# A change to a kernel

A Trainium2 kernel in Tile. Each change is traced through the code before it is run; then its result is given, and at the end why.

## The inputs

From the reference program:

~~~python
D_MODEL = 1024
BATCH = 1
SEQ = 256
DEPTH = 1
GLA_HEADS = 4
GLA_DK = D_MODEL // 2
GLA_DV = D_MODEL
GLA_DKH = GLA_DK // GLA_HEADS
GLA_DVH = GLA_DV // GLA_HEADS
GATE_RANK = 16
GATE_TAU = 16.0
CHUNK = 64
CONV_DIM = D_MODEL
CONV_WIDTH = 3
IN_SIZES = (GLA_DK, GLA_DK, GLA_DV, GATE_RANK, GLA_DV, CONV_DIM, CONV_DIM, CONV_DIM, D_MODEL, D_MODEL)
IN_COLS = sum(IN_SIZES)
IN_SPLITS = tuple(int(s) for s in np.cumsum(IN_SIZES)[:-1])
N_GROUPS = 8
EXPERTS_PER_GROUP = 8
N_EXPERTS = N_GROUPS * EXPERTS_PER_GROUP
TOP_K = 2
D_EXPERT = D_MODEL // 2
MOE_BLOCK = 256
EPS = 1e-6
kernel_name = "hybrid_gla_shortconv_hiermoe_adaln"
_drawn_inputs = setup_inputs
def setup_inputs(seed: int = 0) -> dict:
    key = jax.random.key(seed)
    ks = jax.random.split(key, 24)
    D, L = D_MODEL, DEPTH
    def nrm(k, shape, scale):
        return jax.random.normal(k, shape, jnp.float32) * scale
    return {
        "x": nrm(ks[0], (BATCH, SEQ, D), 1.0),
        "c": nrm(ks[1], (BATCH, D), 1.0),
        "mod_w": nrm(ks[2], (L, D, 6 * D), 0.5 * D ** -0.5),
        "mod_b": nrm(ks[3], (L, 6 * D), 0.02),
        "norm1_g": 1.0 + nrm(ks[4], (L, D), 0.02),
        "w_in": nrm(ks[5], (L, D, IN_COLS), D ** -0.5),
        "gate_w2": nrm(ks[6], (L, GATE_RANK, GLA_DK), GATE_RANK ** -0.5),
        "gate_b": nrm(ks[7], (L, GLA_DK), 0.1),
        "gla_norm_g": 1.0 + nrm(ks[8], (L, GLA_DV), 0.02),
        "conv_w": nrm(ks[9], (L, CONV_WIDTH, CONV_DIM), CONV_WIDTH ** -0.5),
        "w_gla_out": nrm(ks[10], (L, GLA_DV, D), GLA_DV ** -0.5),
        "w_conv_out": nrm(ks[11], (L, CONV_DIM, D), CONV_DIM ** -0.5),
        "w_out": nrm(ks[12], (L, D, D), D ** -0.5),
        "norm2_g": 1.0 + nrm(ks[13], (L, D), 0.02),
        "router_group_w": nrm(ks[14], (L, D, N_GROUPS), D ** -0.5),
        "router_group_b": nrm(ks[15], (L, N_GROUPS), 0.01),
        "router_expert_w": nrm(ks[16], (L, D, N_EXPERTS), D ** -0.5),
        "router_expert_b": nrm(ks[17], (L, N_EXPERTS), 0.01),
        "expert_w1": nrm(ks[18], (L, N_EXPERTS, D, D_EXPERT), D ** -0.5),
        "expert_w3": nrm(ks[19], (L, N_EXPERTS, D, D_EXPERT), D ** -0.5),
        "expert_w2": nrm(ks[20], (L, N_EXPERTS, D_EXPERT, D), D_EXPERT ** -0.5),
        "final_norm_g": 1.0 + nrm(ks[21], (D,), 0.02),
    }
def setup_inputs(seed=0):
    import zlib
    import numpy as np
    out = dict(_drawn_inputs(seed))
    spreads = {}
    factors = {'norm1_g': 5.977,
     'gate_w2': 3.72,
     'gate_b': 8.0,
     'gla_norm_g': 64.0,
     'norm2_g': 24.999,
     'router_group_b': 64.0,
     'router_expert_b': 64.0,
     'final_norm_g': 7.704}
    for name, (base, spread) in spreads.items():
        noise = np.random.default_rng([zlib.crc32(name.encode()), seed]).standard_normal(out[name].shape)
        drawn = base * np.exp(spread * noise) if base else spread * noise
        out[name] = __import__('jax').numpy.asarray(drawn.astype(out[name].dtype))
    for name, factor in factors.items():
        out[name] = (out[name] * factor).astype(out[name].dtype)
    return out
~~~

## The kernel

This version passes the check below. Parts that the changes do not touch are left out, as marked.

~~~python
from contextlib import ExitStack
import concourse.bass as bass
import concourse.tile as tile
from concourse import mybir
from concourse._compat import with_exitstack
F32 = mybir.dt.float32
F32R = mybir.dt.float32r
BF = mybir.dt.bfloat16
I32 = mybir.dt.int32
U32 = mybir.dt.uint32
AF = mybir.ActivationFunctionType
OP = mybir.AluOpType
AX = mybir.AxisListType
D = 1024
KT = 8
TOK = 256
TT = 2
H = 4
NE = 64
CAP = 32
EPG = 4
NGRP = NE // EPG
NU = 12
NOV = 15
# ... lines 25 to 30 stand in the diff
LA = 5
SPLIT = ("T6", "T7", "T3")
EPS = 1e-6
CB, CN1, CN2, CGG, CCW, CGB, NCOL = 0, 48, 56, 64, 72, 96, 100
class Stream:
    def __init__(self, nc, pool, ring, blocks, units):
        self.nc, self.pool, self.ring, self.blocks, self.units = nc, pool, ring, blocks, units
        self.nb, self.at, self.last = 0, {}, {}
        self.tiles, self.tags, self.n = {}, {}, 0
    def bfree(self, i):
        if self.nb < len(self.blocks):
            key, src = self.blocks[self.nb]
            self.nb += 1
# ... lines 44 to 61 left out
    def free(self, tag):
        if self.n == len(self.units):
            return
        key, pieces = self.units[self.n]
        self.n += 1
        t = self.slot(tag)
        self.tiles[key], self.tags[key] = t, tag
        for dst, src in pieces:
            self.nc.sync.dma_start(dst(t), src)
    def done(self, key, keep=False):
        tag = self.tags.pop(key)
        del self.tiles[key]
        if not keep:
            self.free(tag)
        return tag
@with_exitstack
def trunk_kernel(ctx: ExitStack, tc: tile.TileContext, xT: bass.AP, c: bass.AP, modw: bass.AP,
                 cols: bass.AP, win: bass.AP, wgd: bass.AP, gw2: bass.AP, wr: bass.AP,
                 rb: bass.AP, fg: bass.AP, ew: bass.AP, out: bass.AP):
    nc = tc.nc
    V, S, T, G = nc.vector, nc.scalar, nc.tensor, nc.gpsimd
    sm = ctx.enter_context(tc.tile_pool(name="sm", bufs=1))
    big = ctx.enter_context(tc.tile_pool(name="big", bufs=1))
    pm = ctx.enter_context(tc.tile_pool(name="pm", bufs=1, space=bass.MemoryType.PSUM))
    pz_cm = tc.tile_pool(name="pz", bufs=1, space=bass.MemoryType.PSUM)
    pz = pz_cm.__enter__()
    ctx.enter_context(tc.manual_schedule())
    rot = {"m": 0, "z": 0}
    mring = [0, 1, 2, 3]
    def mt(*shape):
        i = mring[rot["m"] % len(mring)]
        rot["m"] += 1
        return pm.tile([128, *(shape or (512,))], F32, name="m", tag=f"M{i}")
    def zt(*shape):
        i = rot["z"] % 4
        rot["z"] += 1
        return pz.tile([128, *(shape or (2, TOK))], F32, name="z", tag=f"Z{i}")
    def bcast_rows(ap, n):
# ... lines 100 to 112 stand in the diff
    for n, b in enumerate(MODS):
        mod_at.setdefault(b, []).append((4 + n // 4, n % 4))
    blocks = []
# ... lines 116 to 123 stand in the diff
        for m, i in mod_at.get(j - LA, ()):
            blocks.append((("m", m, i), modw[m, :, 1024 * i:1024 * i + 1024]))
    units = []
    last = NGRP - 1
    for g in range(NGRP):
        for u in range(NU):
            if g < last or u < KT:
                units.append((("e", g, u), [(lambda t: t, ew[g, u])]))
                continue
            c0, cw, fs = LASTW[u - KT]
            pieces = []
            for n, f in enumerate(fs):
                src = ew[g, KT + f].rearrange("p (j d) -> p j d", j=EPG)[:, :, c0:c0 + cw]
                pieces.append((lambda t, n=n, w=EPG * cw: t[:, n * w:n * w + w].rearrange("p (j d) -> p j d", j=EPG),
                               src))
            units.append((("e", g, u), pieces))
    ring = big.tile([128, NB, 1024], F32, name="ring", tag="R")
    st = Stream(nc, big, ring, blocks, units)
    def unit(*u):
        return st.tiles[u].rearrange("p (b k) -> p b k", b=4)
    xt = big.tile([128, 4, 1024], F32, name="xt", tag="T5")
    cB, scr = xt[:, 2], xt[:, 3]
# ... lines 146 to 154 stand in the diff
    wgt = e11[:, 1024:1280].rearrange("p (k r) -> p k r", k=KT)
    gw2t = e11[:, 1536:2048]
    gdt = e11[:, 2048:2304]
    jp = e11[:, 2304:2432].bitcast(I32)
    gt2 = sm.tile([128, 1024], F32, name="gt")
    wrt = gt2[:, 0:576].rearrange("p (k e) -> p k e", k=KT)
    rbt = gt2[:, 576:648]
# ... lines 162 to 169 stand in the diff
    ident = sm.tile([128, 128], F32, name="ident")
    V.tensor_scalar(ident, jp, 0.0, None, op0=OP.is_equal)
    cmask = sm.tile([128, 128], I32, name="cmask")
    V.tensor_scalar(cmask, jp, 0.0, None, op0=OP.is_ge)
# ... lines 174 to 181 stand in the diff
    G.iota(iog, pattern=[[128, NGRP + 4]], base=0, channel_multiplier=0,
           allow_small_or_imprecise_dtypes=True)
    G.memset(smask, 1.0)
    G.memset(smask.rearrange("p (c t) -> p c t", t=64)[:, :, 0:1], 0.0)
    P1 = sm.tile([128, 2, TT, 128], F32, name="P1")
    G.memset(P1, 0.0)
    for h in range(H):
        G.memset(P1[32 * h:32 * h + 1, h // 2, h % 2], 1.0)
    scr2 = sm.tile([128, 256], F32, name="scr2")
    modc = sm.tile([128, 48], F32, name="modc")
    dum = sm.tile([128, 1], F32, name="dum")
    def mod_blk(i, b):
        V.scalar_tensor_tensor(scr, st.block("m", i, b), 1.0, cB, op0=OP.mult, op1=OP.mult,
                               accum_out=modc[:, 4 * i + b:4 * i + b + 1])
        st.bdone("m", i, b)
    def mod_add(i):
        s = slice(4 * i, 4 * i + 4)
        V.tensor_add(modc[:, s], modc[:, s], colt[:, CB + 4 * i:CB + 4 * i + 4])
    t8 = big.tile([128, 2, 2048], F32, name="t8", tag="T8")
    xnt, hf = (t8[:, i].rearrange("p (k t) -> p k t", k=KT) for i in range(2))
    A1 = sm.tile([128, KT], F32, name="A1")
    hhl = big.tile([128, 2, KT, TOK], F32R, name="hhl", tag="T4")
    hl = (hhl[:, 0], hhl[:, 1])
# ... lines 205 to 211 stand in the diff
            mod_blk(2 * i, b)
            mod_blk(2 * i + 1, b)
        S.activation(A1[:, k:k + 1], modc[:, 8 * i + b:8 * i + b + 1], AF.Identity,
                     scale=colt[:, CN1 + k:CN1 + k + 1], bias=b1[:, k:k + 1])
        sh = modc[:, 8 * i + 4 + b:8 * i + 5 + b]
        S.activation(sh, sh, AF.Identity, bias=colt[:, CB + 8 * i + 4 + b:CB + 8 * i + 5 + b])
        S.activation(hf[:, k], xnt[:, k], AF.Identity, scale=A1[:, k:k + 1], bias=sh)
        S.copy(hl[0][:, k], hf[:, k])
    def h_lo(k):
        V.tensor_sub(hl[1][:, k], hf[:, k], hl[0][:, k].bitcast(F32))
    for i in range(2):
        ps = mt()
        T.matmul(ps, onesf[0:1, :], crow[:, 512 * i:512 * i + 512], start=True, stop=True)
        S.activation(cB[:, 512 * i:512 * i + 512], ps, AF.Silu)
# ... lines 226 to 251 stand in the diff
        return p % 3 if p <= XS else (p - XS - 1) % 2
    def sp(b):
        return spt[sp_slot(b)][:, b % 2]
    def split_h(b):
        if b >= len(items):
            return
        kind, n, i = items[b]
        S.copy(sp(b)[:, 0], st.block("w", n, i))
    def split_l(b):
        if b >= len(items):
            return
        kind, n, i = items[b]
        t = sp(b)
        V.tensor_sub(t[:, 1], st.block("w", n, i), t[:, 0].bitcast(F32))
        st.bdone("w", n, i)
    PASSES = ((0, 0), (0, 1), (1, 0))
    def mm_blk(b, ps, rhs, k0=0, k1=KT, clear=True):
        t = sp(b).rearrange("p s (k m) -> p s k m", k=KT)
        for k in range(k0, k1):
# ... lines 271 to 284 stand in the diff
            for n, (ws, rs) in enumerate(PASSES):
                for hh in range(2):
                    T.matmul(pv[tt][hh], hl[rs][:, kk, 128 * tt:128 * tt + 128],
                             t[:, ws, 512 * hh:512 * hh + 512],
# ... lines 289 to 304 stand in the diff
    def late_loads():
        S.dma_start(wrt, wr)
        S.dma_start(rbt, bcast_rows(rb, 72))
    L = {}
    t9 = big.tile([128, 4, 1024], F32, name="t9", tag="T9")
    gb = big.tile([128, 4, H, TOK], F32, name="gb", tag="T10")
    la, bb, eb, enb = (t9[:, i].rearrange("p (h t) -> p h t", h=H) for i in range(4))
    L["sr"], L["osq"] = (t9[:, 2 * i:2 * i + 2].rearrange("p a (k t) -> p (a k) t", t=TOK) for i in range(2))
    L["v"] = t8[:, 0].rearrange("p (t d) -> p t d", t=2)
    L["o"] = hf
    ekb, qt, kt_, ks = (gb[:, i] for i in range(4))
    decay = sm.tile([128, H, 4], F32, name="decay")
    b4 = bb.rearrange("p h (c t) -> p (h c) t", t=64)
    def gate0():
        ps = zt(512)
        for k in range(KT):
            j = k % 4
            T.matmul(ps[32 * j:32 * j + 32, :TOK], wgt[:, k], hf[:, k], start=(k < 4), stop=(k >= 4))
        L["pg"] = ps
    def gate0b():
        S.copy(gdt, L["pg"][:, :TOK])
    def gate1(i):
        ps = zt()
        for j in range(2):
# ... lines 329 to 334 stand in the diff
    def gate_min():
        for h in range(H):
            S.activation(la[:, h], L["pg", h // 2][:, h % 2], AF.Relu, bias=ngb[:, h:h + 1], scale=-1.0)
    def gate2():
        S.activation(bb, bb, AF.Exp, scale=-1.0)
    def gate3():
        S.activation(bb, bb, AF.Ln, bias=onec)
    def gate4():
        V.tensor_add(la, la, bb)
        V.tensor_tensor_scan(fl(bb), smask, fl(la), 0.0, op0=OP.mult, op1=OP.add)
    def gate5():
        S.activation(eb, bb, AF.Exp, scale=-1.0 / 16)
    def gate6():
        V.tensor_sub(ekb.rearrange("p h (c t) -> p (h c) t", t=64),
                     b4[:, :, 63:64].to_broadcast([128, 16, 64]), b4)
    def gate7():
        V.tensor_copy(decay, eb.rearrange("p h (c t) -> p h c t", t=64)[:, :, :, 63])
    def gate8():
        S.activation(enb, bb, AF.Exp, scale=1.0 / 16)
        S.activation(ekb, ekb, AF.Exp, scale=-1.0 / 16)
    def gla_setup():
        g2 = big.tile([128, 4, 1024], F32, name="gc", tag="T11")
        L["kst"] = g2[:, 0].rearrange("p (t d) -> p t d", t=2)
        L["at"] = g2[:, 1].rearrange("p (t h i) -> p t h i", t=2, h=H)
        for ch, i in ((1, 2), (2, 3), (3, 0)):
            L["S", ch] = g2[:, i].rearrange("p (h d) -> p h d", h=H)
        G.memset(g2[:, 1], 0.0)
    def gla_kst():
        L["pk"] = []
        for tt in range(TT):
            ps = mt(H, 128)
            for h in range(H):
                T.transpose(ps[:, h], ks[:, h, 128 * tt:128 * tt + 128], ident)
            L["pk"].append(ps)
    def gla_kst2():
        for tt in range(TT):
            S.copy(L["kst"][:, tt], fl(L["pk"][tt]))
    def gla_attn():
        L["pa"] = []
        for tt in range(TT):
            s = slice(128 * tt, 128 * tt + 128)
            ps = mt(H, 128)
            for h in range(H):
                T.matmul(ps[:, h], kt_[:, h, s], qt[:, h, s], start=True, stop=True)
            L["pa"].append(ps)
    def gla_attn2(tt):
        V.copy_predicated(L["at"][:, tt], cmask[:, None, :].to_broadcast([128, H, 128]), L["pa"][tt])
    def gla_state(*chs):
        for ch in chs:
            L["ps", ch] = [mt(2, 256) for _ in range(2)]
        for h in range(H):
            for ch in chs:
                tt, r = ch // 2, slice(64 * (ch % 2), 64 * (ch % 2) + 64)
                T.matmul(L["ps", ch][h // 2][:, h % 2], L["kst"][r, tt, 128 * h:128 * h + 128],
                         L["v"][r, tt, 256 * h:256 * h + 256], start=True, stop=True)
    def gla_state2(ch):
        new = L["S", ch + 1]
        for h in range(H):
            if ch == 0:
                S.copy(new[:, h], L["ps", ch][h // 2][:, h % 2])
            else:
                V.scalar_tensor_tensor(new[:, h], L["S", ch][:, h], decay[:, h, ch:ch + 1],
                                       L["ps", ch][h // 2][:, h % 2], op0=OP.mult, op1=OP.add)
    def gla_o(h):
        ps = mt(2, TOK)
        vt = L["v"]
        for a in range(2):
            f = 256 * h + 128 * a
            for tt in range(TT):
                s = slice(128 * tt, 128 * tt + 128)
                T.matmul(ps[:, a, s], vt[:, tt, f:f + 128], L["at"][:, tt, h],
                         start=(a == 0 and tt == 0), stop=False, skip_group_check=True)
            for ch in range(1, 4):
                s = slice(64 * ch, 64 * ch + 64)
                T.matmul(ps[:, a, s], L["S", ch][:, h, 128 * a:128 * a + 128], qt[:, h, s],
                         start=False, stop=(a == 1 and ch == 3), skip_group_check=True)
        L["po", h] = ps
    def gla_o2(h):
        S.copy(L["o"][:, 2 * h:2 * h + 2], L["po", h])
        S.activation(L["osq"][:, 2 * h:2 * h + 2], L["po", h], AF.Square)
    def gla_ss():
        ps = mt()
        for a in range(2):
            for h in range(H):
                T.matmul(ps[32 * h:32 * h + 32, :TOK], onesf[:, :32], L["osq"][:, 2 * h + a],
                         start=(a == 0), stop=(a == 1))
        L["pr"] = ps
    def gla_ss2():
        S.activation(scr2, L["pr"][:, :TOK], AF.Sqrt, bias=epsc, scale=1.0 / 256)
    def gla_ss3():
        V.reciprocal(scr2, scr2)
    def gla_ss4():
        L["rso"] = []
        for h in range(H):
            if h % 2 == 0:
                L["rso"].append(mt(2, TOK))
            T.matmul(L["rso"][h // 2][:, h % 2], P1[:, h // 2, h % 2], scr2, start=True, stop=True)
    def o_norm(h):
        oT = L["o"]
        o = oT[:, 2 * h:2 * h + 2]
        V.tensor_mul(o, o, L["rso"][h // 2][:, h % 2:h % 2 + 1].to_broadcast([128, 2, TOK]))
        for k in (2 * h, 2 * h + 1):
            V.scalar_tensor_tensor(oT[:, k], oT[:, k], colt[:, CGG + k:CGG + k + 1], L["sr"][:, k],
                                   op0=OP.mult, op1=OP.mult)
    def put_h(dst, x, s):
        S.copy(dst[:, 0, s], x)
    def put_l(dst, x, s):
# ... lines 442 to 455 stand in the diff
                                       t[:, d:], op0=OP.mult, op1=OP.add)
    todo = {}
    def at(i, f, *a):
        todo.setdefault(i, []).append((f, a))
    def first(i, f, *a):
# ... lines 461 to 512 stand in the diff
            if i == 3:
                at(b, mod_add, m)
    A2 = sm.tile([128, KT], F32, name="A2")
    B2 = modc[:, 24:32]
    rconst = sm.tile([128, 72], F32, name="rconst")
    ssq = sm.tile([128, TT, 5], F32, name="ssq")
    r8 = xt[:, 2:4].rearrange("p a b -> p (a b)")
    def pre_router():
        V.scalar_tensor_tensor(A2, modc[:, 32:40], 1.0, colt[:, CN2:CN2 + 8], op0=OP.add, op1=OP.mult)
        ps = mt()
        for k in range(KT):
            T.matmul(ps[:, :72], B2[:, k:k + 1].to_broadcast([128, 128]), wrt[:, k],
                     start=(k == 0), stop=(k == KT - 1))
        V.tensor_add(rconst, ps[:, :72], rbt)
        V.tensor_mul(wrt, wrt, A2[:, :, None].to_broadcast([128, KT, 72]))
        S.activation(dum, epsc, AF.Sqrt)
    at(74, pre_router)
    def x1_out(k, ps):
        V.scalar_tensor_tensor(xres[:, k], ps, modc[:, 16 + k:17 + k], xres[:, k], op0=OP.mult, op1=OP.add)
    def x1_logits(k, pt):
        for tt in range(TT):
            s = slice(128 * tt, 128 * tt + 128)
            T.transpose(pt(tt), xres[:, k, s], ident)
            T.matmul(L["pl"][:, tt, :72], xres[:, k, s], wrt[:, k], start=(k == 0 and tt == 0),
                     stop=(k == 7), skip_group_check=True)
    def x1_stats(q):
        pt = mt(TT, 2, 128)
        for j in range(2):
            x1_logits(2 * q + j, lambda tt: pt[:, tt, j])
        for tt in range(TT):
            S.activation(scr2, fl(pt[:, tt]), AF.Square, accum_out=ssq[:, tt, q:q + 1])
        acc4 = L["acc"].rearrange("p t (q d) -> p t q d", q=4)
        S.copy(acc4[:, :, q], pt.rearrange("p t j d -> p t (j d)"))
    def x1_stat(k):
        pt = [mt(128) for _ in range(TT)]
        x1_logits(k, lambda tt: pt[tt])
        c = slice(128 * k, 128 * k + 128)
        V.tensor_copy(L["acc"][:, 1, c], pt[1])
        S.activation(scr2[:, 0:128], pt[0], AF.Square, accum_out=ssq[:, 0, k - 3:k - 2])
        V.scalar_tensor_tensor(scr2[:, 128:256], L["acc"][:, 1, c], 1.0, L["acc"][:, 1, c], op0=OP.mult, op1=OP.mult,
                               accum_out=ssq[:, 1, k - 3:k - 2])
        S.copy(L["acc"][:, 0, c], pt[0])
# ... lines 555 to 564 stand in the diff
                                   op0=OP.mult, op1=OP.mult)
    def k_evac(j):
        s = slice(2 * j, 2 * j + 2)
        V.tensor_mul(ks[:, s], pk[j], ekb[:, s])
        V.tensor_mul(kt_[:, s], pk[j], enb[:, s])
# ... lines 570 to 585 stand in the diff
                (V.tensor_copy if tt else S.copy)(L["v"][:, tt, 512 * hh:512 * hh + 512], pv[tt][hh])
# ... lines 587 to 593 stand in the diff
            at(b + 1, x1_stat, 4 + i)
            return
        half = int(n[1:])
        q = 2 * half + i // 2
        s = slice(2 * q, 2 * q + 2)
        if i % 2 == 0:
            return
# ... lines 601 to 611 stand in the diff
            pre(b + 4, b_evac, q, ps)
            at(b + 5, b_high, q)
            at(b + 6, b_low, q)
        elif kind in "ag":
            if kind == "a" and q == 0:
                L["sg"] = big.tile([128, 2, KT, TOK], F32, name="sg", tag="T8")
            S.activation(L["sg"][:, 0 if kind == "a" else 1, s], ps, AF.Sigmoid)
# ... lines 619 to 625 stand in the diff
            y, t = L["sg"][:, 0, s], L["sg"][:, 1, s]
            V.tensor_mul(t, t, ps)
            V.tensor_add(y, y, t)
            put_h(L["yhl"], y, s)
            if q < 3:
                at(b + 1, put_l, L["yhl"], y, s)
            else:
                put_l(L["yhl"], y, s)
                at(b, st.free, "T9")
                at(b + 2, o_setup)
        elif kind == "O":
# ... lines 637 to 639 left out
    def o_setup():
        wk = big.tile([128, 2, TT, D], F32, name="wk", tag="T8")
        L["acc"], L["h2"] = wk[:, 0], wk[:, 1]
        L["pl"] = mt(2, 128)
        mring.remove((rot["m"] - 1) % 4)
        rot["m"] = 0
    def run(b):
        for f, a in todo.pop(b, []):
            f(*a)
    pend = None
    nb = len(items)
    for b in range(LA):
# ... lines 652 to 669 stand in the diff
            evac(b, *pend)
        run((b, "pre"))
# ... lines 672 to 681 stand in the diff
            if n == "O0" and i == 0:
                mm_blk(b, ps[:, 0], rhs, 0, 6)
                mm_blk(b + 1, ps[:, 1], rhs, 0, 6, clear=False)
                mm_blk(b, ps[:, 0], rhs, 6, 8)
            elif n == "O0" and i == 1:
                mm_blk(b, ps[:, 1], rhs, 6, 8)
            elif n == "O1" and i >= 2:
# ... lines 689 to 691 left out
        pend = (kind, n, i, ps)
        if b % 2 and all(sp_slot(a) != sp_slot(b) for a in range(b + 1, nb)):
            st.free(SPLIT[sp_slot(b)])
    st.free("T4")
    evac(nb, *pend)
    run(nb)
    run(nb + 1)
    acc, h2 = L["acc"], L["h2"]
    assert not todo
    rs = sm.tile([128, 4], F32, name="rs")
    pl = L["pl"]
    V.tensor_reduce(rs[:, 2:4], ssq, axis=AX.X, op=OP.add)
    S.activation(rs[:, 0:2], rs[:, 2:4], AF.Sqrt, bias=epsc, scale=1.0 / D)
    V.reciprocal(rs[:, 0:2], rs[:, 0:2])
# ... lines 706 to 729 left out
    osum = sm.tile([128, 2, 64], BF, name="osum")
    def keep_warm(n):
        for _ in range(n):
            T.matmul(warm, ident, xres[:, 0:2].rearrange("p k t -> p (k t)"), start=True, stop=True)
    warm = zt(512)
    rank = sm.tile([128, 2, 2], F32, name="rank")
    dst = sm.tile([128, 2, 2], F32, name="dst")
    dov = sm.tile([128, 2, 2], F32, name="dov")
    wt = sm.tile([128, 2, 2], F32, name="wt")
    dg = sm.tile([128, 4, NGRP], F32, name="dg")
    dgo = sm.tile([128, 4, 4], F32, name="dgo")
    ebi = sm.tile([128, 3, 16], I32, name="ebi")
    for tt in range(TT):
        V.scalar_tensor_tensor(lg[:, tt], pl[:, tt, :72], rs[:, tt:tt + 1], rconst, op0=OP.mult, op1=OP.add)
    for tt in range(TT):
        V.max(gm[:, tt], lg[:, tt, :8])
    for tt in range(TT):
        V.max_index(gi[:, tt], gm[:, tt], lg[:, tt, :8])
    for tt in range(TT):
        S.activation(h2[:, tt], acc[:, tt], AF.Copy, scale=rs[:, tt:tt + 1])
    V.tensor_tensor(off8, io[:, None, :8].to_broadcast([128, 2, 8]), gi[:, :, 0:1].to_broadcast([128, 2, 8]),
                    op=OP.not_equal)
    V.scalar_tensor_tensor(lm.rearrange("p t (g e) -> p t g e", g=8), off8[:, :, :, None].to_broadcast([128, 2, 8, 8]),
                           -3.0e38, lg[:, :, 8:72].rearrange("p t (g e) -> p t g e", g=8), op0=OP.mult, op1=OP.add)
    for tt in range(TT):
        V.max(em[:, tt], lm[:, tt])
    for tt in range(TT):
        V.max_index(ei[:, tt], em[:, tt], lm[:, tt])
    V.tensor_tensor(OO, io[:, None, None, :64].to_broadcast([128, 2, 2, 64]),
                    ei[:, :, 0:2, None].to_broadcast([128, 2, 2, 64]), op=OP.is_equal)
# ... lines 760 to 762 left out
    pc = mt(4, 64)
    T.matmul(pc[:, 0], tri, osum[:, 0], start=True, stop=True)
    T.matmul(pc[:, 1], tri, osum[:, 1], start=True, stop=False)
    T.matmul(pc[:, 1], onesb, osum[:, 0], start=False, stop=True)
    T.matmul(pc[:, 2], onesb, osum[:, 0], start=True, stop=False)
    T.matmul(pc[:, 2], onesb, osum[:, 1], start=False, stop=True)
    keep_warm(WARM[1])
    for tt in range(TT):
# ... lines 771 to 774 left out
    V.tensor_scalar(big8, rank, float(CAP), 8192.0, op0=OP.is_ge, op1=OP.mult)
    V.tensor_add(dst, dst, big8)
    S.copy(cnt, pc[:, 2])
    pz_cm.__exit__(None, None, None)
    pa = ctx.enter_context(tc.tile_pool(name="pa", bufs=2, space=bass.MemoryType.PSUM))
    mring[:] = [(mring[0] + i) % 4 for i in range(4)]
    rot["m"] = 0
    def weights():
        V.tensor_scalar(nm[:, :, 0], gm[:, :, 0], -1.0, None, op0=OP.mult)
        V.tensor_scalar(nm[:, :, 1], em[:, :, 0], -1.0, None, op0=OP.mult)
        for tt in range(TT):
            S.activation(ex[:, 0:8], lg[:, tt, :8], AF.Exp, bias=nm[:, tt, 0:1], accum_out=zz[:, tt, 0:1])
            S.activation(ex, lm[:, tt], AF.Exp, bias=nm[:, tt, 1:2], accum_out=zz[:, tt, 1:2])
            S.activation(pw[:, tt], em[:, tt, 0:2], AF.Exp, bias=nm[:, tt, 1:2])
        V.reciprocal(zz, zz)
        for tt in range(TT):
            V.tensor_scalar(pw[:, tt], pw[:, tt], zz[:, tt, 1:2], None, op0=OP.mult)
        V.tensor_add(rs[:, 2:4], pw[:, :, 0], pw[:, :, 1])
        V.reciprocal(rs[:, 2:4], rs[:, 2:4])
        for tt in range(TT):
            V.tensor_scalar(wt[:, tt], pw[:, tt], rs[:, 2 + tt:3 + tt], zz[:, tt, 0:1], op0=OP.mult, op1=OP.mult)
    def overflow_tables():
        V.tensor_scalar(xb, cnt, float(CAP), None, op0=OP.is_gt)
        for m in range(2, 8):
            V.scalar_tensor_tensor(xb, cnt, float(CAP * m), xb, op0=OP.is_gt, op1=OP.add)
        V.tensor_tensor_scan(incl, onesf[:, :64], xb, 0.0, op0=OP.mult, op1=OP.add)
        V.tensor_sub(excl, incl, xb)
        for k, ot in enumerate((O1, O2)):
# ... lines 803 to 805 left out
        V.scalar_tensor_tensor(dov, ovs, float(CAP), rank, op0=OP.mult, op1=OP.add)
        V.tensor_scalar(big8, rank, float(CAP), 8192.0, op0=OP.is_lt, op1=OP.mult)
        V.scalar_tensor_tensor(dov, dov, -float(CAP), big8, op0=OP.add, op1=OP.add)
        V.tensor_sub(dgo, dov.rearrange("p t k -> p (t k)")[:, :, None].to_broadcast([128, 4, 4]),
                     iog[:, None, 0:4].to_broadcast([128, 4, 4]))
        cmp = gt2[:, 0:NOV * 64].rearrange("p (b e) -> p b e", b=NOV)
        V.tensor_tensor(cmp, incl[:, None, :].to_broadcast([128, NOV, 64]),
                        io[:, :NOV, None].to_broadcast([128, NOV, 64]), op=OP.is_le)
        V.memset(ebi, 0)
        ef = fl(pr)[:, 0:NOV]
        V.tensor_reduce(ef, cmp, axis=AX.X, op=OP.add)
# ... lines 817 to 820 left out
    Pm = sm.tile([128, TT, 128], F32, name="Pm")
# ... lines 822 to 828 left out
    def gather_part(xg, i):
        ps = mt(2, 128)
        for j in range(2):
            for tt in range(TT):
                f = 256 * i + 128 * j
                T.matmul(ps[:, j], h2[:, tt, f:f + 128], Pm[:, tt], start=(tt == 0), stop=(tt == 1))
        for j in range(2):
            k = 2 * i + j
            if i % 2 == 0:
                S.activation(xg[:, k], ps[:, j], AF.Identity, bias=B2[:, k:k + 1], scale=A2[:, k:k + 1])
# ... lines 839 to 845 left out
        for tt in range(TT):
# ... lines 847 to 849 left out
        ps = mt(TT, 128)
        for tt in range(TT):
# ... lines 852 to 871 left out
    def evac_y(ps, c0=0, c1=D):
        V.tensor_mul(X["y"][:, c0:c1], ps[:, c0:c1], X["g2r"][:, c0:c1])
    def combine(key, c0=0, c1=D):
        pwt = X["w", key]
        for c in range(c0, c1, 512):
            w = min(512, c1 - c)
            s = slice(c, c + w)
            for tt in range(TT):
                ps = mt()
                T.matmul(ps[:, :w], pwt[:, tt], X["y"][:, s], start=True, stop=True)
                V.tensor_add(acc[:, tt, s], acc[:, tt, s], ps[:, :w])
    for tt in range(TT):
        V.tensor_scalar(P1[:, 0, tt], io, dst[:, tt, 0:1], None, op0=OP.is_equal)
    for tt in range(TT):
        V.scalar_tensor_tensor(Pm[:, tt], io, dst[:, tt, 1:2], P1[:, 0, tt], op0=OP.is_equal, op1=OP.add)
    X["xg"] = [xt[:, i].rearrange("p (k s) -> p k s", k=KT) for i in range(2)]
    X["y"], X["g2r"] = xt[:, 2], xt[:, 3]
    X[0] = X["xg"][0]
    def after_start():
        V.tensor_sub(dg, dst.rearrange("p t k -> p (t k)")[:, :, None].to_broadcast([128, 4, NGRP]),
                     iog[:, None, 0:NGRP].to_broadcast([128, 4, NGRP]))
        for tt in range(TT):
# ... lines 894 to 896 left out
        S.activation(dum, epsc, AF.Silu)
    def after_start2():
        slot_weights(0)
        for hh in range(2):
            p = mt(4, 128)
            for k in range(4):
                cc = 40 + 4 * hh + k
                T.transpose(p[:, k], modc[:, cc:cc + 1].to_broadcast([128, 128]), ident)
            S.copy(X["g2r"][:, 512 * hh:512 * hh + 512], fl(p))
    def overflow(tag):
        n = nc.values_load(ebi[0:1, 0, 15:16], min_val=0, max_val=NOV)
        rows = ew.rearrange("g u p (j d) -> (g u p) j d", j=EPG)
        with tc.If(n > 0):
            for og in range(4):
                with tc.If(n > 4 * og):
                    nb = min(4, NOV - 4 * og)
                    regs = []
                    for j in range(nb):
                        b = 4 * og + j
                        regs.append((G.value_load(ebi[0:1, 1, b:b + 1], min_val=0, max_val=NGRP - 1),
                                     G.value_load(ebi[0:1, 2, b:b + 1], min_val=0, max_val=EPG - 1)))
                    def load(u):
                        t = st.slot(tag).rearrange("p (j d) -> p j d", j=EPG)
                        for j in range(EPG):
                            hi, lo = regs[min(j, nb - 1)]
                            G.dma_start(t[:, j:j + 1], rows[bass.ds(hi * (NU * 128) + u * 128, 128),
                                                                 bass.ds(lo, 1)])
# ... lines 924 to 927 left out
                    ps = pa.tile([128, D], F32, name="a")
                    for u in range(KT):
                        l1_unit(ps, "o", u, load(u))
                    act(ps)
                    ps = pa.tile([128, D], F32, name="a")
                    for f in range(4):
                        l2_unit(ps, f, load(KT + f))
# ... lines 935 to 939 left out
    for g in range(NGRP):
        if g == OVG:
            combine(g - 1)
            held = st.done(("e", g - 1, NU - 1), keep=True)
# ... lines 944 to 947 left out
            st.free(held)
        ps = pa.tile([128, D], F32, name="a")
        for u in range(KT):
# ... lines 951 to 953 left out
            st.done(("e", g, u))
# ... lines 955 to 964 left out
        if g == last:
            S.dma_start(fgr, bcast_rows(fg, D))
        act(ps)
        ps = pa.tile([128, D], F32, name="a")
        if g < last:
            for f in range(4):
                l2_unit(ps, f, unit("e", g, KT + f))
                if not (g + 1 == OVG and f == 3):
                    st.done(("e", g, KT + f))
            evac_y(ps)
    S.activation(dum, epsc, AF.Sqrt)
    def last_mm(u):
        c0, cw, fs = LASTW[u]
        w = st.tiles["e", last, KT + u].rearrange("p (n j d) -> p n j d", n=len(fs), j=EPG)
        for n, f in enumerate(fs):
            for j in range(EPG):
                T.matmul(ps[32 * j:32 * j + 32, c0:c0 + cw], gT[:, f, 32 * j:32 * j + 32], w[:, n, j],
                         start=(f == 0), stop=(f == 3))
    def last_part(n, c0, c1, tail=False):
        evac_y(ps, c0, c1)
        combine(last, c0, c1)
        for tt in range(TT):
            a = acc[:, tt, c0:c1]
            if tail and tt == 1:
                V.scalar_tensor_tensor(sq[:, c0:c1], a, 1.0, a, op0=OP.mult, op1=OP.mult,
                                       accum_out=ssq[:, tt, n:n + 1])
            else:
                S.activation(sq[:, c0:c1], a, AF.Square, accum_out=ssq[:, tt, n:n + 1])
    def last_weigh(c0, c1):
        V.tensor_mul(acc[:, :, c0:c1], acc[:, :, c0:c1], fgr[:, None, c0:c1].to_broadcast([128, TT, c1 - c0]))
# ... lines 995 to 1002 left out
    last_part(2, 768, D, True)
    V.tensor_reduce(rs[:, 2:4], ssq[:, :, 0:3], axis=AX.X, op=OP.add)
    S.activation(rs[:, 0:2], rs[:, 2:4], AF.Sqrt, bias=epsc, scale=1.0 / D)
    last_weigh(768, D)
    V.reciprocal(rs[:, 0:2], rs[:, 0:2])
    for hh in range(2):
        s = slice(512 * hh, 512 * hh + 512)
        V.tensor_scalar(acc[:, 0, s], acc[:, 0, s], rs[:, 0:1], None, op0=OP.mult)
        nc.sync.dma_start(out[0:128, s], acc[:, 0, s])
        S.activation(acc[:, 1, s], acc[:, 1, s], AF.Copy, scale=rs[:, 1:2])
        S.dma_start(out[128:256, s], acc[:, 1, s])
_INS = ["xT", "c", "modw", "cols", "win", "wgd", "gw2", "wr", "rb", "fg", "ew"]
def layouts(inp):
    import numpy as np
    a = {k: np.asarray(v) for k, v in inp.items()}
    def col(v):
        return v.reshape(-1, 128).T
    def fm(w):
        return w.reshape(KT, 128, 4, 128).transpose(1, 2, 0, 3).reshape(128, 4096)
    units = [(1, 0), (0, 0), (1, 1), (0, 1)] + [(ch, i) for ch in (2, 3, 4, 5) for i in range(2)]
    mw = a["mod_w"][0].reshape(D, 6, 2, 4, 128).transpose(1, 2, 4, 3, 0)
    mods = [mw[u].reshape(128, 4096) for u in units]
    modw = np.stack(mods)
    mb = a["mod_b"][0].reshape(6, 2, 512)
    mb = np.concatenate([mb[u] for u in units])
    cols = np.concatenate([col(mb), col(a["norm1_g"][0]), col(a["norm2_g"][0]), col(a["gla_norm_g"][0]),
                           col(a["conv_w"][0]), col(a["gate_b"][0])], axis=1)
# ... lines 1030 to 1036 stand in the diff
    for n in ("w_gla_out", "w_conv_out", "w_out"):
        win += [fm(a[n][0][:, 512 * i:512 * i + 512]) for i in range(2)]
    w13 = np.concatenate([a["expert_w1"][0], a["expert_w3"][0]], axis=2).reshape(NGRP, EPG, KT, 128, 1024)
    w2 = a["expert_w2"][0].reshape(NGRP, EPG, 4, 128, 1024)
    ew = np.concatenate([w13, w2], axis=2).transpose(0, 2, 3, 1, 4).reshape(NGRP, NU, 128, 4096)
    rw = np.concatenate([a["router_group_w"][0], a["router_expert_w"][0]], axis=1)
    return {
        "xT": a["x"][0].T.reshape(KT, 128, TOK).transpose(1, 0, 2).reshape(128, KT, TOK),
        "c": a["c"][0],
        "modw": modw, "cols": cols, "win": np.stack(win),
        "wgd": np.pad(w[:, 2048:2064].reshape(KT, 128, 16).transpose(1, 0, 2), ((0, 0), (0, 0), (0, 16))),
        "gw2": np.tile(np.pad(a["gate_w2"][0], ((0, 16), (0, 0))), (4, 1)),
        "wr": rw.reshape(KT, 128, 72).transpose(1, 0, 2),
# ... lines 1050 to 1052 left out
def kernel(**inputs):
# ... lines 1054 to 1058 left out
    for name, a in layouts(inputs).items():
        a = np.ascontiguousarray(a)
        arrays[f"in_{name}_dram"] = a
        args[name] = nc.dram_tensor(f"in_{name}_dram", a.shape, mybir.dt.from_np(a.dtype), kind="ExternalInput").ap()
    res = nc.dram_tensor("out_0_dram", (TOK, D), F32, kind="ExternalOutput").ap()
# ... lines 1064 to 1066 left out
    return r.results[0]["out_0_dram"].reshape(1, TOK, D)
~~~

## The check

Each version is built for the chip and then run in the instruction-level simulator with its race detector on. The run must end, and the outputs must be finite and agree with the reference within bounds. A version can fail by a data race, a semaphore race, a deadlock, NaN or inf, wrong values, a read of memory that it has not written, or a refusal by the build. The simulator fills memory that was never written with NaN and refuses most reads of bytes that still belong to an earlier tile. Tile gives a tile its slot at its first write; tiles of one tag take their slots in the order in which the code first writes them, while other ready work may be reordered; a deadlock over slots is found when the kernel is built.

## Change 1, to the kernel above

~~~diff
--- before.py
+++ after.py
@@ -25,6 +25,7 @@
 LASTW = ((0, 512, (0, 1)), (0, 512, (2, 3)), (512, 256, (0, 1, 2, 3)), (768, 256, (0, 1, 2, 3)))
 NB = 12
 WARM = (4, 2)
+START = (8, 4, 4)
 XS = 38
 MODS = (19, 24, 26, 26, 27, 28, 28, 29, 29, 30, 30, 31, 31, 31, 32, 32, 33, 47, 47, 49, 52, 52, 53, 53, 55, 56, 57,
         57, 59, 60, 62, 65)
@@ -100,13 +101,12 @@
         return bass.AP(tensor=ap.tensor, offset=ap.offset, ap=[[0, 128], [1, n]])
     def fl(t):
         return t.rearrange("p a b -> p (a b)")
-    worder = ["v0", "v1", "q", "k", "r0", "r1", "c0", "c1", "h0", "h1", "b0", "b1",
+    worder = ["v0", "v1", "qk0", "qk1", "r0", "r1", "c0", "c1", "h0", "h1", "b0", "b1",
               "a0", "a1", "g0", "g1", "A0", "A1", "C0", "C1", "O0", "O1"]
     wpos = {n: i for i, n in enumerate(worder)}
     items = []
-    for half, vn in (("A", "v0"), ("B", "v1")):
-        items += [("v" + half, vn, i) for i in range(4)]
-        items += [(n + half, n, i + 2 * (half == "B")) for n in "qk" for i in range(2)]
+    for k in range(KT):
+        items += [("v", f"v{k // 4}", k % 4), ("qk", f"qk{k // 4}", k % 4)]
     for n in worder[4:]:
         items += [(n[0], n, i) for i in range(4)]
     mod_at = {}
@@ -116,8 +116,8 @@
     for j in range(len(items) + LA):
         if j < len(items):
             kind, n, i = items[j]
-            if kind[0] == "v":
-                o = 2 * (kind == "vB")
+            if kind == "v":
+                o = 2 * int(n[1:])
                 blocks += [(("m", o, i), modw[o, :, 1024 * i:1024 * i + 1024]),
                            (("m", o + 1, i), modw[o + 1, :, 1024 * i:1024 * i + 1024])]
             blocks.append((("w", n, i), win[wpos[n], :, 1024 * i:1024 * i + 1024]))
@@ -146,9 +146,9 @@
     xres = xt[:, 0:2].rearrange("p a (k t) -> p (a k) t", t=TOK)
     e11 = big.tile([128, 4096], F32, name="e11", tag="T11")
     crow = e11[0:1, 3072:4096]
-    nc.sync.dma_start(crow, bass.AP(tensor=c.tensor, offset=c.offset, ap=[[D, 1], [1, D]]))
+    S.dma_start(crow, bass.AP(tensor=c.tensor, offset=c.offset, ap=[[D, 1], [1, D]]))
     for i in range(2):
-        nc.sync.dma_start(xres[:, 4 * i:4 * i + 4], xT[:, 4 * i:4 * i + 4])
+        (S if i else nc.sync).dma_start(xres[:, 4 * i:4 * i + 4], xT[:, 4 * i:4 * i + 4])
     colt = sm.tile([128, NCOL], F32, name="colt")
     S.dma_start(colt, cols)
     smask = e11[:, 0:1024]
@@ -162,8 +162,15 @@
     for i in range(NB):
         st.bfree(i)
     G.iota(jp, pattern=[[1, 128]], base=0, channel_multiplier=-1)
+    onesb = sm.tile([128, 128], BF, name="onesb")
+    V.memset(onesb, 1.0)
     onesf = sm.tile([128, 128], F32, name="onesf")
     V.memset(onesf, 1.0)
+    cold = zt(512)
+    def start_warm(n):
+        for _ in range(n):
+            T.matmul(cold, onesb, onesb[:, None, :].to_broadcast([128, 4, 128]), start=True, stop=True)
+    start_warm(START[0])
     epsc = sm.tile([128, 1], F32, name="epsc")
     V.memset(epsc, EPS)
     onec = onesf[:, 0:1]
@@ -174,8 +181,6 @@
     V.memset(cmask[0:64, 64:128], 0)
     tri = sm.tile([128, 128], BF, name="tri")
     V.tensor_scalar(tri, jp, 0.0, None, op0=OP.is_gt)
-    onesb = sm.tile([128, 128], BF, name="onesb")
-    V.memset(onesb, 1.0)
     io = sm.tile([128, 128], F32, name="io")
     G.iota(io, pattern=[[1, 128]], base=0, channel_multiplier=0, allow_small_or_imprecise_dtypes=True)
     iog = sm.tile([128, NGRP + 4], F32, name="iog")
@@ -205,7 +210,7 @@
     b1 = sm.tile([128, KT], F32, name="b1")
     ngb = sm.tile([128, H], F32, name="ngb")
     def xnorm(k):
-        V.tensor_mul(xnt[:, k], xres[:, k], rstd1 if k else pr1[:, :TOK])
+        (G if k else V).tensor_mul(xnt[:, k], xres[:, k], rstd1)
     def h_mod(k):
         i, b = k // 4, k % 4
         if k > 0:
@@ -226,26 +231,22 @@
     V.tensor_mul(xnt[:, 0:4], xres[:, 0:4], xres[:, 0:4])
     S.activation(xnt[:, 4:8], xres[:, 4:8], AF.Square)
     S.activation(dum, epsc, AF.Sqrt)
-    for n in (4, 2, 1):
-        V.tensor_add(xnt[:, 0:n], xnt[:, 0:n], xnt[:, n:2 * n])
-    ps = mt(2, 256)
-    for tt in range(TT):
-        T.matmul(ps[:, tt, 0:1], xnt[:, 0, 128 * tt:128 * tt + 128], onec, start=True, stop=True)
-    rc = sm.tile([128, TT], F32, name="rc")
-    S.activation(rc, ps[:, :, 0], AF.Sqrt, bias=epsc, scale=1.0 / D)
+    start_warm(START[1])
+    ps = mt()
+    for k in range(KT):
+        T.matmul(ps[:, :TOK], onesf, xnt[:, k], start=(k == 0), stop=(k == KT - 1))
+    start_warm(START[2])
+    rstd1 = scr2
+    S.activation(rstd1, ps[:, :TOK], AF.Sqrt, bias=epsc, scale=1.0 / D)
     for i in range(2):
         V.tensor_scalar(b1[:, 4 * i:4 * i + 4], colt[:, CB + 8 * i:CB + 8 * i + 4], 1.0, None, op0=OP.add)
     V.tensor_mul(b1, b1, colt[:, CN1:CN1 + 8])
     V.tensor_scalar(ngb, colt[:, CGB:CGB + H], -1.0, None, op0=OP.mult)
     mod_blk(0, 0)
-    V.reciprocal(rc, rc)
-    pr1 = mt()
-    for tt in range(TT):
-        T.transpose(pr1[:, 128 * tt:128 * tt + 128], rc[:, tt:tt + 1].to_broadcast([128, 128]), ident)
-    rstd1 = scr2
-    S.copy(rstd1, pr1[:, :TOK])
     mod_blk(1, 0)
-    xnorm(0)
+    V.reciprocal(rstd1, rstd1)
+    for k in range(KT):
+        xnorm(k)
     spt = [big.tile([128, 2, 2, 1024], F32R, name="sp", tag=t) for t in SPLIT]
     def sp_slot(b):
         p = b // 2
@@ -271,14 +272,14 @@
             for n, (ws, rs) in enumerate(PASSES):
                 T.matmul(ps, t[:, ws, k], rhs[rs][:, k], start=(clear and k == 0 and n == 0),
                          stop=(k == KT - 1 and n == 2), skip_group_check=True)
-    def mm_half(b, kind, i, pb):
-        t = sp(b).rearrange("p s (j k m) -> p s j k m", j=2, k=4)
-        for j in range(2):
-            for k in range(4):
-                for n, (ws, rs) in enumerate(PASSES):
-                    T.matmul(pb[i % 2][:, j], t[:, ws, j, k], hl[rs][:, k + 4 * (i // 2)],
-                             start=(kind[1] == "A" and j == 0 and k == 0 and n == 0),
-                             stop=(kind[1] == "B" and j == 1 and k == 3 and n == 2), skip_group_check=True)
+    def mm_qk(b, kk):
+        t = sp(b).rearrange("p s (h m) -> p s h m", h=2 * H)
+        for h in range(2 * H):
+            pb = (pq, pk)[h // H][h % H // 2]
+            for n, (ws, rs) in enumerate(PASSES):
+                T.matmul(pb[:, h % 2], t[:, ws, h], hl[rs][:, kk],
+                         start=(kk == 0 and h % 2 == 0 and n == 0),
+                         stop=(kk == KT - 1 and h % 2 == 1 and n == 2), skip_group_check=True)
     def mm_v(b, kk, pv):
         t = sp(b)
         for tt in range(TT):
@@ -289,16 +290,13 @@
                              start=(kk == 0 and n == 0), stop=(kk == 7 and n == 2))
     def prep(b):
         kind, n, i = items[b]
-        k = 4 * (kind == "vB") + i
-        if kind[0] == "v":
-            h_mod(k)
+        if kind == "v":
+            h_mod(b // 2)
         if b > 0:
             split_l(b - 1)
         split_h(b)
-        if kind[0] == "v":
-            if k < KT - 1:
-                xnorm(k + 1)
-            h_lo(k)
+        if kind == "v":
+            h_lo(b // 2)
     def small_loads():
         S.dma_start(wgt, wgd)
         S.dma_start(gw2t, gw2)
@@ -329,6 +327,7 @@
             h = 2 * i + j
             T.matmul(ps[:, j], gw2t[:, 128 * h:128 * h + 128], gdt, start=True, stop=True)
         L["pg", i] = ps
+        rot["z"] += i
     def gate_abs():
         for h in range(H):
             S.activation(bb[:, h], L["pg", h // 2][:, h % 2], AF.Abs, bias=colt[:, CGB + h:CGB + h + 1])
@@ -442,14 +441,14 @@
         V.tensor_sub(dst[:, 1, s], x, dst[:, 0, s].bitcast(F32))
     def o_split(h, f):
         if f is put_h and h == 0:
-            L["ohl"] = big.tile([128, 2, KT, TOK], F32R, name="ohl", tag="T10")
+            L["ohl"] = big.tile([128, 2, KT, TOK], F32R, name="ohl", tag="T11")
         f(L["ohl"], L["o"][:, 2 * h:2 * h + 2], slice(2 * h, 2 * h + 2))
     def conv_tap0(s):
         for k in range(s.start, s.stop):
-            S.activation(L["cu"][:, 1, k], L["cu"][:, 0, k], AF.Identity, scale=colt[:, CCW + 16 + k:CCW + 17 + k])
+            S.activation(cu1[:, k], cu0[:, k], AF.Identity, scale=colt[:, CCW + 16 + k:CCW + 17 + k])
     def conv_taps(s):
         for k in range(s.start, s.stop):
-            u, t = L["cu"][:, 0, k], L["cu"][:, 1, k]
+            u, t = cu0[:, k], cu1[:, k]
             for j in (1, 0):
                 d = 2 - j
                 V.scalar_tensor_tensor(t[:, d:], u[:, :TOK - d], colt[:, CCW + 8 * j + k:CCW + 8 * j + k + 1],
@@ -461,52 +460,52 @@
         todo.setdefault((i, "first"), []).append((f, a))
     def pre(i, f, *a):
         todo.setdefault((i, "pre"), []).append((f, a))
-    at(1, small_loads)
-    at(12, late_loads)
-    first(12, lambda: v_evac())
-    at(13, gate0)
-    first(14, gate0b)
-    at(14, gate1, 0)
-    at(14, gate1, 1)
-    first(15, gate_abs)
-    pre(15, gate_min)
-    first(16, gate2)
-    first(17, gate3)
-    at(17, gate4)
-    at(18, gate6)
-    first(19, gate5)
-    first(20, gate8)
-    at(20, gate7)
-    at(20, lambda: k_evac(0))
-    at(21, lambda: k_evac(1))
-    at(22, lambda: q_evac())
-    at(22, gla_setup)
-    at(24, gla_kst)
-    at(25, gla_attn)
-    first(25, gla_kst2)
-    pre(26, gla_attn2, 0)
-    pre(26, gla_attn2, 1)
-    at(26, gla_state, 0, 1)
-    first(27, gla_state2, 0)
-    pre(27, gla_state2, 1)
-    at(28, gla_state, 2)
-    pre(29, gla_state2, 2)
-    at(30, gla_o, 0)
-    at(30, gla_o, 1)
-    first(31, gla_o2, 0)
-    first(31, gla_o2, 1)
-    at(31, gla_o, 2)
-    at(31, gla_o, 3)
-    first(32, gla_o2, 2)
-    first(32, gla_o2, 3)
-    at(33, gla_ss)
-    first(34, gla_ss2)
-    pre(35, gla_ss3)
-    at(36, gla_ss4)
+    at(8, small_loads)
+    at(14, late_loads)
+    first(15, lambda: v_evac())
+    at(16, gate0)
+    first(17, gate0b)
+    at(17, gate1, 0)
+    at(17, gate1, 1)
+    first(18, gate_abs)
+    pre(18, gate_min)
+    first(19, gate2)
+    first(20, gate3)
+    at(20, gate4)
+    at(21, gate6)
+    first(22, gate5)
+    first(23, gate8)
+    at(23, gate7)
+    at(23, lambda: k_evac(0))
+    at(24, lambda: k_evac(1))
+    at(25, lambda: q_evac())
+    at(25, gla_setup)
+    at(27, gla_kst)
+    at(28, gla_attn)
+    first(28, gla_kst2)
+    pre(29, gla_attn2, 0)
+    pre(29, gla_attn2, 1)
+    at(29, gla_state, 0, 1)
+    first(30, gla_state2, 0)
+    pre(30, gla_state2, 1)
+    at(31, gla_state, 2)
+    pre(32, gla_state2, 2)
+    at(33, gla_o, 0)
+    at(33, gla_o, 1)
+    first(34, gla_o2, 0)
+    first(34, gla_o2, 1)
+    at(34, gla_o, 2)
+    at(34, gla_o, 3)
+    first(35, gla_o2, 2)
+    first(35, gla_o2, 3)
+    at(36, gla_ss)
+    first(37, gla_ss2)
+    pre(38, gla_ss3)
+    at(39, gla_ss4)
     for h in range(H):
-        at(38 + 2 * h, o_norm, h)
-        at(40 + 2 * h, o_split, h, put_h)
-        at(41 + 2 * h, o_split, h, put_l)
+        at(40 + 2 * h, o_norm, h)
+        at(42 + 2 * h, o_split, h, put_h)
+        at(43 + 2 * h, o_split, h, put_l)
     for b, ms in mod_at.items():
         for m, i in ms:
             at(b, mod_blk, m, i)
@@ -555,10 +554,9 @@
     pv = [[zt(512) for _ in range(2)] for _ in range(TT)]
     pk, pq = ([pm.tile([128, 2, TOK], F32, name="m", tag=f"M{2 * j + i}") for i in range(2)] for j in range(2))
     ps = None
-    def conv_setup():
-        L["cu"] = big.tile([128, 2, KT, TOK], F32, name="cu", tag="T11")
+    cu1, cu0 = (gb[:, 2 * i:2 * i + 2].rearrange("p a h t -> p (a h) t") for i in range(2))
     def c_evac(s, ps):
-        S.copy(L["cu"][:, 0, s], ps)
+        S.copy(cu0[:, s], ps)
     def q_evac():
         for j in range(2):
             V.scalar_tensor_tensor(qt[:, 2 * j:2 * j + 2], pq[j], 128.0 ** -0.5, eb[:, 2 * j:2 * j + 2],
@@ -570,16 +568,16 @@
     def b_evac(q, ps):
         if q == 0:
             L["chl"] = big.tile([128, 2, KT, TOK], F32R, name="chl", tag="T9")
-        x = L["cu"][:, 1, 2 * q:2 * q + 2]
+        x = cu1[:, 2 * q:2 * q + 2]
         V.tensor_mul(x, x, ps)
     def b_high(q):
         s = slice(2 * q, 2 * q + 2)
-        put_h(L["chl"], L["cu"][:, 1, s], s)
+        put_h(L["chl"], cu1[:, s], s)
     def b_low(q):
         s = slice(2 * q, 2 * q + 2)
-        put_l(L["chl"], L["cu"][:, 1, s], s)
+        put_l(L["chl"], cu1[:, s], s)
         if q == 3:
-            st.free("T11")
+            st.free("T10")
     def v_evac():
         for hh in range(2):
             for tt in range(TT):
@@ -587,7 +585,7 @@
     def r_evac(q, ps):
         S.activation(L["sr"][:, 2 * q:2 * q + 2], ps, AF.Silu)
     def evac(b, kind, n, i, ps):
-        if kind[0] in "vqk":
+        if kind in ("v", "qk"):
             return
         if n == "O1" and i >= 2:
             x1_out(4 + i, ps[i - 2][:, 0])
@@ -601,11 +599,9 @@
         if kind == "r":
             pre(b + 5, r_evac, q, ps)
         elif kind == "c":
-            if q == 0:
-                pre(b + 5, conv_setup)
             pre(b + 5, c_evac, s, ps)
         elif kind == "h":
-            V.tensor_mul(L["cu"][:, 0, s], L["cu"][:, 0, s], ps)
+            V.tensor_mul(cu0[:, s], cu0[:, s], ps)
             at(b + 1, conv_tap0, s)
             at(b + 2, conv_taps, s)
         elif kind == "b":
@@ -619,7 +615,7 @@
         elif kind == "A":
             V.tensor_mul(L["sg"][:, 0, s], L["sg"][:, 0, s], ps)
             if q == 3:
-                st.free("T10")
+                st.free("T11")
         elif kind == "C":
             if q == 0:
                 L["yhl"] = big.tile([128, 2, KT, TOK], F32R, name="yhl", tag="T4")
@@ -652,18 +648,18 @@
         prep(b)
     ahead = {}
     for b in range(LA, nb):
-        if items[b][0][0] not in "vqk":
+        if items[b][0] not in ("v", "qk"):
             ahead.setdefault(b - (LA if b // 2 <= XS + 2 else LA - 2), []).append(b)
     for b, (kind, n, i) in enumerate(items):
-        if i % 2 == 0 and kind[0] not in "vqk":
+        if i % 2 == 0 and kind not in ("v", "qk"):
             ps = (zt(), zt()) if n == "O1" and i == 2 else zt()
         nxts = ahead.get(b, ())
-        early = b + LA < nb and items[b + LA][0][0] in "vqk"
+        early = b + LA < nb and items[b + LA][0] in ("v", "qk")
         run((b, "first"))
         if early:
             prep(b + LA)
         for nxt in nxts:
-            if items[nxt - 1][0] == "kB":
+            if items[nxt - 1][0] == "qk":
                 split_l(nxt - 1)
             split_h(nxt)
         if pend:
@@ -672,10 +668,10 @@
         for nxt in nxts:
             split_l(nxt)
         run(b)
-        if kind[0] == "v":
-            mm_v(b, 4 * (kind == "vB") + i, pv)
-        elif kind[0] in "qk":
-            mm_half(b, kind, i, pq if kind[0] == "q" else pk)
+        if kind == "v":
+            mm_v(b, b // 2, pv)
+        elif kind == "qk":
+            mm_qk(b, b // 2)
         else:
             rhs = {"A": "ohl", "C": "chl", "O": "yhl"}.get(kind)
             rhs = hl if rhs is None else (L[rhs][:, 0], L[rhs][:, 1])
@@ -1030,7 +1026,7 @@
     w = a["w_in"][0]
     win = [w[512 * i:512 * i + 512, 1024:2048].reshape(4, 128, D).transpose(1, 0, 2).reshape(128, 4096)
            for i in range(2)]
-    win += [w[:, 512 * i:512 * i + 512].reshape(2, 4, 128, 4, 128).transpose(2, 0, 3, 1, 4).reshape(128, 4096)
+    win += [w[512 * i:512 * i + 512, 0:1024].reshape(4, 128, D).transpose(1, 0, 2).reshape(128, 4096)
             for i in range(2)]
     for base in (2064, 4112, 5136, 3088, 6160, 7184):
         win += [fm(w[:, base + 512 * i:base + 512 * i + 512]) for i in range(2)]
~~~

### Trace

1. Hunks in order.
 - START = (8, 4, 4) added.
 - worder/items: blocks now alternate v, qk; kinds become "v" and "qk"; stream order of `blocks` follows.
 - `crow` and the second half of `xres` load from the S queue.
 - `onesb` is made earlier; `cold = zt(512)` takes a Z bank; `start_warm` added.
 - `xnorm` runs on G for k > 0. The norm becomes eight `onesf` matmuls into one M bank, with `rstd1 = scr2` written directly; one `mt()` fewer.
 - `mm_half` becomes `mm_qk`; `prep` indexes by b // 2.
 - `rot["z"] += i` in gate1.
 - `ohl` moves from T10 to T11; `cu` becomes the views cu0/cu1 of `gb` (T10); the two `st.free` tags swap.
 - Todo indices shift by 3 (o_norm and o_split by 2), small_loads to 8, late_loads to 14.
 - Host layout of the q/k weight.

2. Items. `for k in range(KT)` gives 16 items: b=0 v0/0, b=1 qk0/0, b=2 v0/1, ..., b=8 v1/0, b=14 v1/3, b=15 qk1/3. Then 18 names of 4 give 88 in all, as before. r0 starts at 16, c0 24, h0 32, b0 40, a0 48, A0 64, C0 72, O0 80.

3. Layout. `w[512 * i:512 * i + 512, 0:1024].reshape(4, 128, D).transpose(1, 0, 2)` puts input row 512i+128j+p at partition p, block j, columns q then k. Block ("qk1", 3) is rows 896 to 1023, and b=15 gives kk=7: same rows. `"p s (h m) -> p s h m", h=2 * H` gives m=128, so h=0..3 are q heads and 4..7 k heads. `(pq, pk)[h // H][h % H // 2]` with `[:, h % 2]` puts head 3 in pq[1][:, 1] and head 4 in pk[0][:, 0], which is what q_evac and k_evac slice. Values agree.

4. PSUM bits in mm_qk. At b=1, h=0, n=0, start clears the bank, then n=1,2 add. h=1 writes the other columns without start: the bits there are clear, so it overwrites, and then adds. The Trainium skill's PSUM page allows exactly this: first_mm only on the first matmul in the bank, with later groups on disjoint columns. At kk=1..7 nothing starts. Stop falls at kk=7 on odd h. No partial sum is lost.

5. Ring. The first 12 blocks are m00, m10, v0/0, qk0/0, m01, m11, v0/1, qk0/1, m02, m12, v0/2, qk0/2. mod_blk(0,0) and (1,0) free two; prep(1) frees v0/0; prep(2) frees m01 and m11, then qk0/0. That is out of order by two within a window of 12, so every block is issued before its use. The last, k=7, is m(2,3) and m(3,3), before w v1/3 at prep(14): `o = 2 * int(n[1:])` gives 2. `items[nxt - 1][0] == "qk"` holds only for nxt=16, at b=11, after prep(15) at b=10 did split_h(15). No split is missed or doubled.

6. hl timing. prep(14) runs at b=9 and fills hf[:,7] and hl; mm_v uses k=7 at b=14. For sp, at odd b prep(b+5) writes half 0 of the slot whose half 0 was used at b-1. That closes.

7. Norm. xnt holds squares in all eight k (V for 0..3, S for 4..7). `T.matmul(ps[:, :TOK], onesf, xnt[:, k], ...)` sums over partitions and over k, giving the total per token on every partition; sqrt with scale 1/D, then `V.reciprocal(rstd1, rstd1)`. The [128,256] result matches xres[:, k]. The squares are read by the PE before xnorm overwrites xnt, and Tile tracks that. G's three operands are SBUF, so the no-PSUM rule for GpSimd holds; the old k=0 path read PSUM, the new one does not. `rstd1` is bound before xnorm's first call. scr2 is next written by gla_ss2 at 37, long after.

8. cold. `onesb` is written by `V.memset` before start_warm. The stationary is [128,128] bf16; the moving operand is `onesb[:, None, :].to_broadcast([128, 4, 128])`, 512 elements per partition with a zero step; the output is 512 fp32 columns, one bank. Would the builder refuse a 3-D moving view against a 2-D output? Element counts agree and the partition dim is dim 0, so the hardware rules hold. No printed line shows the builder's shape check. This stays a residual doubt, not a finding. cold is never read and nothing else uses its bank meanwhile.

9. Z rotation. cold is Z0 (count 1); pv takes Z1, Z2, Z3, Z0 (count 5). cold's last write precedes mm_v at b=0, on the same engine. v_evac at first(15) follows mm_v k=7 at b=14. At b=16 ps is Z1, then gate0 takes Z2; at 17 gate1(0) takes Z3, gate1(1) takes Z0, count 9, plus 1 is 10. At b=18 ps is Z2: gate0b read it at first(17). At b=20 it is Z3 and at 22 Z0: pg was read by 18. Without the added skip, b=18 would have taken Z1, whose r data is read only at pre(23); the skip avoids that cycle. At b=24 Z1 returns, after pre(23). Steady state: allocate at b0, delayed evacuation at b0+7, reuse at b0+8. At 86 the two tiles are Z0 and Z1, last allocated at 78 and 80, both evacuated by 82; warm is Z2, from 82, evacuated at 84. All close.

10. M rotation. Startup now uses M0, M1, M2; pk and pq name M0..M3 and are read by 25. Then kst M3,M0 at 27 (read first 28); attn M1,M2 at 28 (read pre 29); state 0,1 all four at 29 (read at 30); state 2 M3,M0 at 31 (read pre 32); gla_o M1,M2 at 33 and M3,M0 at 34 (read first 34 and 35); ss M1 at 36; ss4 M2,M3 at 39, read through 46; pre_router M0 at 74. pl is count 21, M1; `mring.remove((rot["m"] - 1) % 4)` removes 1, leaving [0,2,3]. mring[0] is 0, so the later reset gives [0,1,2,3], and pl's last printed read is before that. No cycle.

11. T10 views. cu1 covers ekb and qt; cu0 covers kt_ and ks. c_evac q=0 writes kt_ at pre(31); the last reads of kt_ and ks are gla_attn at 28 and gla_kst at 27. conv_tap0 q=0 writes ekb at 35, and ekb was last read at 24. q=2 (b=37, evac 38) writes qt at 39, and qt was last read by gla_o(3) at 34. The multiply by h at 34 follows c at 31; for q=3 it is 40 after 37. conv_taps q=3 at 42 precedes b_evac q=3 at pre(52); b_low q=3 at 54 is the last read, then `st.free("T10")`. Closed.

12. T11. e11's last read is smask in gate4 at 20; gc is first written at 25; its last reads (S, at) are at 34; ohl is first written at 42. A's last matmul is at 71 and `st.free("T11")` at 72. wgt loads at 8, before gate0 at 16.

13. Suspicion: do the later o_norm/o_split collide with tag T9 or T8? chl (T9) is first written by b_high(0): b=41, evac 42, at 47. t9's last read is `L["sr"]` in o_norm(3) at 46. One step apart, in the right order. sg (T8) is first written in evac at 50; the last read of L["o"] is put_l for h=3 at 43+6=49. Again right by one. sr over la and bb: q=0 at pre(23), with la last read at 20; q=2 at pre(27), with bb last read by gate8 at first(23). osq over eb and enb is written from 34, with eb last read at 25.

14. Gate shift: abs 18, min pre 18, exp 19, ln and scan 20, gate6 at 21, eb 22, gate8 first 23, k_evac 23 and 24, q_evac 25. Each reads what an earlier step wrote. Tag sizes stay 4096 fp32, and `rc` is gone, so no space grows.

15. Weighing. No race, slot cycle or wrong index was found. The riskiest accesses are the two one-step margins of step 13, closed by `at(40 + 2 * h, o_norm, h)` and `at(43 + 2 * h, o_split, h, put_l)`. The remaining doubt is the builder's view of the broadcast moving operand in step 8. The forecast is a pass.

Verdict before the run: it passes the check (chance of passing: 86 in 100).

### Result

The version passed the check.

## Why change 1 passed

A near version deadlocked:

~~~text
DeadlockException: Deadlock detected!
Tile gc_917 (needed by I-918, InstMemset from kernel.py::359) is waiting for a slot of tag 'T11' of pool 'big' (bufs=1); all of that tag's slots are held by e11_71.
Tile z_692 (needed by I-704, InstMatmult from kernel.py::273) is waiting for a slot of tag 'Z1' of pool 'pz' (bufs=1); all of that tag's slots are held by z_621.
If the tiles on a line above must be live at the same time, raise bufs= for their tag or give some of them another tag.
  line 1059, in kernel: with tile.TileContext(nc) as tc:
~~~

From that version to this one:

~~~diff
--- before.py
+++ after.py
@@ -328,4 +328,5 @@
             T.matmul(ps[:, j], gw2t[:, 128 * h:128 * h + 128], gdt, start=True, stop=True)
         L["pg", i] = ps
+        rot["z"] += i
     def gate_abs():
         for h in range(H):
~~~

The place that could most easily break is the Z rotation around the gates. `cold` takes Z0 and `pv` takes Z1, Z2, Z3, Z0, so the counter stands at 5. Block 16 (r) takes Z1, gate0 takes Z2, and gate1 takes Z3 and Z0, which makes 9. `rot["z"] += i` adds 1 on the second gate1 call, so block 18 takes index 10, Z2, whose gate tile was already copied by `gate0b` at `first(17)`. Z1 returns at block 24, after `r_evac` at `pre(23)`.

Without that line block 18 takes Z1. The message fits: z_692, needed by a matmul, waits for Z1 held by z_621, likely the r tile of block 16. The code then gives the cycle. ScalarE's `split_h` of block 24, issued at block 19, overwrites the sp half that block 18's matmuls read. `r_evac` comes later on ScalarE, so it never runs and Z1 is never released.

The T11 entry is likely a consequence: `gc` waits for `e11`, whose `smask` is read by `gate4`, which needs `gate3` on the stalled ScalarE.

The deciding rule comes from the message and the check's text: a tile gets its slot only when the earlier holder is released, and a slot cycle is found at build.

On a chip. No chip run of this version is shown, and a pass in the simulator leaves that open.

The trace in hindsight. The forecast was right. Step 9 decided it: it counted 10 after gate1, put block 18 on Z2, and said that without the skip it would take Z1, read at `pre(23)`. The near version's message agrees. The step named a cycle but did not trace its closing link through `split_h`.

No step states a falsehood. Step 15's "riskiest" ranking put the margins of step 13 first, while the near run broke in step 9's rotation.

The result settles step 8's doubt: the builder accepts the three-dimensional broadcast operand. In step 9, the evacuation of the tile allocated at block 80 rests on left-out lines; so does step 10's end of life for `pl`, which it limits to the printed reads.

To carry over. When a change adds or removes a tile in a shared rotating tag, or delays an evacuation, recount the rotation to the first block whose reader is deferred, and check that the reused bank's reader is issued before the writer that needs it.
